# A change to a kernel

A Trainium2 kernel in raw Bass. Each change is traced through the code before it is run; then its result is given, and at the end why.

## The inputs

From the reference program:

~~~python
D_MODEL = 1024
BATCH = 1
SEQ = 256
DEPTH = 2
N_EVEN = (DEPTH + 1) // 2
N_ODD = DEPTH // 2
A_WIDTH = D_MODEL // 2
A_GROUP = 128
A_GROUPS = A_WIDTH // A_GROUP
A_CHUNK = 128
LN_EPS = 1e-5
B_WIDTH = D_MODEL // 2
B_HEAD = 64
B_HEADS = B_WIDTH // B_HEAD
LORA_W = 64
LORA_A = 64
LORA_G = 128
GN_EPS = 64e-5
SHIFT_W = 3 * B_WIDTH + LORA_W + LORA_A + LORA_G
EVEN_IN = 2 * A_WIDTH + SHIFT_W
C_HEAD = 64
C_HEADS = D_MODEL // C_HEAD
C_PATTERNS = ((128, 1), (512, 4), (2048, 16))
Q_BLOCK = 128
NEG_INF = -1e30
D_FF = 2816
CONV_WIDTH = 3
RMS_EPS = 1e-6
N_EVEN_2 = (DEPTH + 1) // 2
N_ODD_2 = DEPTH // 2
N_SUB = 3
FFN_RES = 0.5
D_FF_2 = ((8 * D_MODEL // 3 + 127) // 128) * 128
POOL_WINDOWS = (2, 4, 8, 16)
POOL_GROUPS = len(POOL_WINDOWS)
POOL_DIM = D_MODEL // 2
POOL_GROUP_DIM = POOL_DIM // POOL_GROUPS
D_SSM = D_MODEL
SSD_HEADDIM = 64
SSD_HEADS = D_SSM // SSD_HEADDIM
SSD_GROUPS = 2
D_STATE = 128
CONV_K = 4
CONV_DIM = D_SSM + 2 * SSD_GROUPS * D_STATE
def setup_inputs(seed=0):
    out = dict(first_inputs(seed))
    for name, value in second_inputs(seed + 1).items():
        if name != "x":
            out[name + "_2"] = value
    for name, value in third_inputs(seed + 2).items():
        if name != "x":
            out[name + "_3"] = value
    return out
def setup_inputs(seed=0):
    import zlib
    import numpy as np
    out = dict(_drawn_inputs(seed))
    spreads = {}
    factors = {'ev_ln_g': 5.213,
     'ev_ln_b': 4.75,
     'ev_b_s': 3.521,
     'ev_w2': 6.523,
     'ev_a0': 2.914,
     'ev_k_k': 8.0,
     'ev_k_a': 6.025,
     'ev_gn_g': 6.441,
     'ev_gn_b': 5.47,
     'od_norm': 8.0,
     'pool_scale_2': 5.388,
     'ssd_conv_b_2': 6.823,
     'ssd_d_2': 6.97,
     'ssd_norm_g_2': 3.486,
     'mla_q_norm_g_2': 8.0,
     'mla_kv_norm_g_2': 7.605,
     'gla_out_norm_3': 3.205,
     'conv_b_3': 4.033}
    for name, (base, spread) in spreads.items():
        noise = np.random.default_rng([zlib.crc32(name.encode()), seed]).standard_normal(out[name].shape)
        drawn = base * np.exp(spread * noise) if base else spread * noise
        out[name] = jnp.asarray(drawn.astype(out[name].dtype))
    for name, factor in factors.items():
        out[name] = (out[name] * factor).astype(out[name].dtype)
    return out
~~~

## The kernel

This version passes the check below. Parts that the changes do not touch are left out, as marked.

~~~python
from contextlib import ExitStack
import numpy as np
import concourse.bass as bass
from concourse import mybir
F32 = mybir.dt.float32
F32R = mybir.dt.float32r
I32 = mybir.dt.int32
ALU = mybir.AluOpType
ACT = mybir.ActivationFunctionType
P = 128
T = 256
NCH = T // P
D = 1024
KD = D // P
DFF = 2816
KF = DFF // P
TILES = 16
UNIT = TILES * P
SLOTS = 3
HALF_E = float(np.exp(-0.5))
# ... lines 21 to 27 left out
STAGES = ['ev', 'ffn0', 'dil', 'ffn1', 'fin1', 'ffn2', 'ssd', 'ffn3', 'ffn4', 'mla', 'ffn5', 'fin2', 'gla', 'ffn6', 'fin3']
BASE = {}
UNITS = 0
for _n, _k, _c in STREAM:
    BASE[_n] = UNITS
# ... lines 33 to 50 left out
CCOL = {}
# ... lines 52 to 56 left out
EPS_COL = {1e-6: 0, 1e-5: 1, 64e-5: 2}
# ... lines 58 to 75 left out
    bias = np.where(many > 0, np.log(np.maximum(many, 1)) * 8.0, -1e30)
    out["dil"] = np.concatenate([bias[:P, :P], bias[P:]], 1)
    bias = np.where(d >= 0, 0.0, -1e30)
# ... lines 79 to 88 left out
    out["ssd"] = np.concatenate([np.tile(cnt, (P, 1)), sel.reshape(P, -1)], 1)
# ... lines 90 to 109 left out
def three_blocks(nc, dram, out, counts):
    S = Steps(counts)
    stack = ExitStack()
    with stack:
        def sb(name, shape, dt=F32):
            return stack.enter_context(nc.sbuf_tensor(name, shape, dt))
        def sem(name):
            return stack.enter_context(nc.semaphore(name))
        ring = sb("ring", [P, SLOTS, UNIT])
        w_hi = sb("w_hi", [P, SLOTS, UNIT], F32R)
        w_lo = sb("w_lo", [P, SLOTS, UNIT], F32R)
        x = sb("x", [P, KD, T])
        hf = sb("hf", [P, KD, T])
        root = sb("root", [P, 3])
        rtok = sb("rtok", [P, 2])
        rms = sb("rms", [P, T])
        rstd = sb("rstd", [P, T])
        vec = sb("vec", [P, NVEC])
        const = sb("const", [P, NCONST])
        mod = sb("mod", [P, 144])
        modg = sb("modg", [P, 48])
# ... lines 131 to 133 left out
        with ExitStack() as over:
            zs = over.enter_context(nc.sbuf_tensor("zs", [P, 2, 2, T], F32))
            acc = over.enter_context(nc.sbuf_tensor("acc", [P, 2, 2, T], F32))
            sil = over.enter_context(nc.sbuf_tensor("sil", [P, 2, T], F32))
            gf = over.enter_context(nc.sbuf_tensor("gf", [P, 2, T], F32))
            g_hi = over.enter_context(nc.sbuf_tensor("g_hi", [P, KF, T], F32R))
            g_lo = over.enter_context(nc.sbuf_tensor("g_lo", [P, KF, T], F32R))
        with ExitStack() as over:
            over.enter_context(nc.sbuf_tensor("below", [P, mixed_size - 8 * T], F32))
            e_hi = over.enter_context(nc.sbuf_tensor("e_hi", [P, 4, T], F32R))
            e_lo = over.enter_context(nc.sbuf_tensor("e_lo", [P, 4, T], F32R))
        with ExitStack() as over:
            p_hi = over.enter_context(nc.sbuf_tensor("p_hi", [P, KD, T], F32R))
            over.enter_context(nc.sbuf_tensor("below_a", [P, T], F32))
            a_hi = over.enter_context(nc.sbuf_tensor("a_hi", [P, 4, T], F32R))
# ... lines 149 to 157 stand in the diff
        lo_ready = [sem(f"lo_ready{i}") for i in range(SLOTS)]
        z_free = sem("z_free")
        taps_done, silu_done, g_done = sem("taps_done"), sem("silu_done"), sem("g_done")
        ghi_done, glo_done = sem("ghi_done"), sem("glo_done")
# ... lines 162 to 167 left out
        def after(name):
            return steps[name.split(":")[0]], S.at(name)
        def step(name):
            S.mark(name)
            return steps[name.split(":")[0]], 1
# ... lines 173 to 176 left out
        def V(name, j=0, n=1):
            return vec[:, VCOL[name] + j:VCOL[name] + j + n]
# ... lines 179 to 182 left out
        def carve(off, *shape):
            n = int(np.prod(shape))
            assert off + n <= mixed_size, (off, shape)
            v = mix[:, off:off + n]
            if len(shape) == 1:
                return v
            names = "abcde"[:len(shape)]
            return v.rearrange(f"p ({' '.join(names)}) -> p {' '.join(names)}", **dict(zip(names[1:], shape[1:])))
        ones, ident, blk64, tri = C("ones"), C("ident"), C("blk64"), C("tri", 256)
        eps_at = {e: const[:, CCOL["eps"] + j:CCOL["eps"] + j + 1] for e, j in EPS_COL.items()}
# ... lines 193 to 202 left out
        def hi(act, n, i=0):
            if not isinstance(i, int) or n < UNITS:
                act.wait_ge(w_full[n % SLOTS], 16 * (n // SLOTS + 1) + i * 16)
                if n >= SLOTS:
                    act.wait_ge(unit_done, n - SLOTS + 1 + i * 3)
                act.activation(w_hi[:, n % SLOTS], ring[:, n % SLOTS], ACT.Copy).then_inc(hi_ready, 1)
        def lo(dve, n, i=0):
            if not isinstance(i, int) or n < UNITS:
                dve.wait_ge(hi_ready, n + 1 + i * 3)
                dve.tensor_tensor(w_lo[:, n % SLOTS], ring[:, n % SLOTS], w_hi[:, n % SLOTS],
                                  ALU.subtract).then_inc(lo_ready[n % SLOTS], 1)
# ... lines 214 to 221 left out
        def product(pe, o, w, a_hi, a_lo, first, last, **kw):
            pe.matmul(o, w[0], a_hi, start=first, stop=False, **kw)
            pe.matmul(o, w[0], a_lo, start=False, stop=False, **kw)
            return pe.matmul(o, w[1], a_hi, start=False, stop=last, **kw)
        def a_unit(pe, n, bank, i=0, blocks=2, ks=KD, parts=None):
            pe.wait_ge(lo_ready[n % SLOTS], n // SLOTS + 1 + i)
            s = n % SLOTS
            if parts:
# ... lines 230 to 236 left out
                for k in range(ks):
                    if k % 2 == 0:
                        pe.wait_ge(*after(f"dve:{parts}.lo{k // 2}"))
                    for b in range(2):
                        c, o = (2 * k + b) * P, ps[bank][:, b * T:(b + 1) * T]
                        done = pe.matmul(o, w_hi[:, s, c:c + P], h_lo[:, k], start=False, stop=b == 1 and k == ks - 1,
                                         skip_group_check=True)
# ... lines 244 to 263 left out
        def b_unit(pe, n, i, a_hi, a_lo, first, last, tag=None, far=False, banks=(2, 3, 4, 5)):
# ... lines 265 to 270 left out
            for kk, b in tiles:
                c = (8 * kk + b) * P
                done = product(pe, down_block(b, far, banks), (w_hi[:, s, c:c + P], w_lo[:, s, c:c + P]), a_hi(kk), a_lo(kk),
                               first and kk == 0 and (b % 2 == 0 or far and b == 7), last and kk == 1 and b % 2 == 1,
                               skip_group_check=True)
                if tag and kk == 1 and b in ((1, 3, 5, 6) if far else (1, 3, 5)):
                    done.then_inc(*step(f"pe:{tag}.b{b // 2}"))
            done.then_inc(unit_done, 1)
        def norm_act(act, tag, src, kb, size, eps, ready, shift=None, dst=0, split=True, between=None):
            norm_act_squares(act, tag, src, kb, eps, ready, dst)
            if between:
                between()
            norm_act_root(act, tag, size, eps)
            if split:
                norm_act_parts(act, tag, kb, shift, dst)
        def square_tiles(tag, kb):
            return [(0, 2), (2, 2), (4, 2), (6, 1), (7, 1)] if tag in STAGES else [(k, 2) for k in range(0, kb, 2)]
        def norm_act_squares(act, tag, src, kb, eps, ready, dst=0):
            for q, (k, n) in enumerate(square_tiles(tag, kb)):
                for w in ready(q):
                    act.wait_ge(*w)
# ... lines 292 to 297 stand in the diff
                           bias=eps_at[eps]).then_inc(*step(f"act:{tag}.rms"))
        def norm_act_parts(act, tag, kb, shift=None, dst=0):
            for k in range(kb):
                act.wait_ge(*after(f"dve:{tag}.h{k}"))
                src, dest = hf[:, dst + k], h_hi[:, dst + k]
                done = act.activation(dest, src, ACT.Copy) if shift is None else \
                    act.activation(dest, src, ACT.Identity, bias=shift(k))
                done.then_inc(*step(f"act:{tag}.hi{k}"))
        def norm_banks(tag):
            return (3, 5) if tag == "mla.kv" else (0, 7) if tag in STAGES else (6, 7)
        def norm_pool(pool, tag):
            for q in range(3):
                pool.wait_ge(*after(f"act:{tag}.sq{q}"))
                pool.tensor_tensor(hf[:, 2 * q], hf[:, 2 * q], hf[:, 2 * q + 1],
                                   ALU.add).then_inc(*step(f"pool:{tag}.pair{q}"))
# ... lines 313 to 315 left out
        def norm_pe(pe, tag, kb, dst=0):
            if tag not in STAGES:
                norm_pe_sums(pe, tag, kb, dst)
                norm_pe_over(pe, tag)
                return
            sums = ps[norm_banks(tag)[0]]
            for k, w in ((0, "pool:{}.pair0"), (2, "pool:{}.pair1"), (6, "act:{}.sq3"), (7, "act:{}.sq4"), (4, "pool:{}.pair2")):
                pe.wait_ge(*after(w.format(tag)))
                for c in range(NCH):
                    done = pe.matmul(sums[:, c:c + 1], hf[:, k, c * P:(c + 1) * P], ones[:, 0:1],
                                     start=k == 0 and c == 0, stop=k == 4 and c == 1, skip_group_check=True)
                if k == 0:
                    keep_warm(pe, 1)
            done.then_inc(*step(f"pe:{tag}.ss"))
            keep_warm(pe, 1)
            norm_pe_over(pe, tag)
            keep_warm(pe, 2)
# ... lines 333 to 341 left out
        def norm_pe_over(pe, tag):
            over = norm_banks(tag)[1]
# ... lines 344 to 347 left out
            done.then_inc(*step(f"pe:{tag}.over"))
        def norm_dve(dve, tag, src, kb, gain, shift=None, dst=0, split=True, to=None):
            norm_dve_root(dve, tag)
            norm_dve_parts(dve, tag, src, kb, gain, shift, dst, split, to)
        def norm_dve_root(dve, tag):
            dve.wait_ge(*after(f"act:{tag}.rms"))
            dve.reciprocal(rtok[:], root[:, 0:2]).then_inc(*step(f"dve:{tag}.rstd"))
        def norm_dve_parts(dve, tag, src, kb, gain, shift=None, dst=0, split=True, to=None):
            dve.wait_ge(*after(f"pe:{tag}.over"))
            rstd_over = ps[norm_banks(tag)[1]][:, 0:T]
            for k in range(kb):
                dve.scalar_tensor_tensor(out=hf[:, dst + k] if to is None else to[:, k], in0=src[:, k],
                                         scalar=gain(k), in1=rstd_over, op0=ALU.mult,
                                         op1=ALU.mult).then_inc(*step(f"dve:{tag}.h{k}"))
            for q in range(kb // 2 if split else 0):
                dve.wait_ge(*after(f"act:{tag}.hi{2 * q + 1}"))
                k = dst + 2 * q
                if shift is None:
                    done = dve.tensor_tensor(h_lo[:, k:k + 2], hf[:, k:k + 2], h_hi[:, k:k + 2], ALU.subtract)
                else:
                    for j in range(2):
# ... lines 369 to 378 stand in the diff
                    o = down_block(b, far)
                    if factor is None and n == 1:
                        done = dve.tensor_tensor(x[:, b], o, x[:, b], ALU.add)
                    elif factor is not None:
                        done = dve.scalar_tensor_tensor(out=x[:, b], in0=o, scalar=factor(b), in1=x[:, b],
                                                        op0=ALU.mult, op1=ALU.add)
                if factor is None and n == 2:
# ... lines 386 to 391 stand in the diff
            for l in range(count[name]):
                if waits[l]:
                    pe.wait_ge(*after(waits[l]))
                far = 2 * l >= KD
                end = l == count[name] - 1
                b_unit(pe, BASE[name] + l, 0, lambda kk: e_hi[:, 2 * l + kk - KD] if far else h_hi[:, (2 * l + kk + shift) % KD],
# ... lines 398 to 404 stand in the diff
                hi(act, BASE[name] + l + SLOTS)
        def b_stage_dve(dve, name, owed=0):
            for l in range(count[name] - owed):
# ... lines 408 to 421 left out
        def a_stage_pe(pe, name, parts, ch, by_token=0, half_last=False, ks=KD, before={}):
# ... lines 423 to 436 left out
        def a_stage_act(act, name, off, ch, tok=None, by_token=0, half_last=False, behind={}):
# ... lines 438 to 444 left out
            if half_last:
                n = b + ch - 1
                act.wait_ge(unit_done, n + 1)
                act.activation(mix[:, off + (ch - 1) * 512:off + (ch - 1) * 512 + T], ps[(n - b) % 3][:, 0:T],
                               ACT.Copy).then_inc(z_free, 1)
                hi(act, n + SLOTS)
            for l in range(ch, ch + by_token):
                act.wait_ge(unit_done, b + l + 1)
                act.activation(tok(l - ch), ps[l % 3][:].rearrange("p (c n) -> p c n", c=2),
                               ACT.Copy).then_inc(z_free, 1)
# ... lines 455 to 462 left out
                    behind[l]()
            dve.wait_ge(z_free, zbase[name] + count[name])
# ... lines 465 to 471 stand in the diff
            for b in range(2):
                done = dve.tensor_tensor_reduce(out=m_ring[:, j, b], in0=m_ring[:, j, b], in1=m_cs, scale=1.0, scalar=0.0,
                                                op0=ALU.mult, op1=ALU.add, accum_out=m_sum[:, 2 * j + b:2 * j + b + 1])
            done.then_inc(m_done, 1)
            if j == 1:
                dve.wait_ge(m_done, 2 * FFN_TURNS * f + 2 + i * 2)
                dve.tensor_tensor(mod[:, bass.ds(36 * f + i * 4, 4)], m_sum[:],
                                  vec[:, bass.ds(VCOL["mod_b_2"] + 36 * f + i * 4, 4)], ALU.add).then_inc(m_part, 1)
                dve.wait_ge(m_part, FFN_TURNS * f + 1 + i)
        def mod_gains(dve, l):
            for q in range(3):
                a, g = 72 * l + 24 * q, 24 * l + 8 * q
                dve.scalar_tensor_tensor(out=modg[:, g:g + 8], in0=mod[:, a + 8:a + 16], scalar=1.0,
                                         in1=V("norm_g_2", g, 8), op0=ALU.add, op1=ALU.mult)
# ... lines 486 to 491 stand in the diff
            up(2, b + 2, 0), up(3, b + 3, 0), down(0, b + 4, 0)
            turns = FFN_TURNS - 1
# ... lines 494 to 499 left out
        skew = nc.dram_tensor("bias_rows", (8, P, 384), F32, kind="Internal").ap()
        def ffn_pe(pe, name, parts):
# ... lines 502 to 513 stand in the diff
                       lambda kk: g_lo[:, 2 * j + kk] if isinstance(i, int) else g_lo[:, 2 * j + kk + 2 * i],
                       j == 0, j == 10, name if j == 10 else None, far=True)
            ffn_order(pe, name, up, down)
        def ffn_act(act, name):
            f = int(name[3:])
# ... lines 519 to 539 stand in the diff
                        hi(act, n + SLOTS, i)
                act.wait_ge(g_done, 22 * f + m + 1 + i * 2)
                dst = g_hi[:, m] if isinstance(i, int) else g_hi[:, m + 2 * i]
                act.activation(dst, gf[:, e], ACT.Copy).then_inc(ghi_done, 1)
                if m == KF - 1:
                    hi(act, n + SLOTS)
            def down(j, n, i):
                if j < 10:
                    hi(act, n + SLOTS, i)
                if j == 0 and name in ("ffn0", "ffn3"):
                    act.wait_ge(load_sem("c"), 16 if name == "ffn0" else 32)
                    act.activation(m_cs, m_cs, ACT.Silu).then_inc(*step(f"act:{name}.c"))
            ffn_order(act, name, up, down)
# ... lines 553 to 560 stand in the diff
                    dve.wait_ge(z_free, zbase[name] + m + 1 + i * 2)
                    for half in range(2):
                        dve.scalar_tensor_tensor(out=acc[:, e, half, 1:T], in0=zs[:, e, half, 0:T - 1],
                                                 scalar=vat("fcw" + name[3:], 44 + 22 * half + m + i * 2),
                                                 in1=acc[:, e, half, 1:T], op0=ALU.mult,
                                                 op1=ALU.add).then_inc(taps_done, 1)
                    for half in range(2):
                        dve.wait_ge(taps_done, k + half + 1 + i * 8)
                        dve.scalar_tensor_tensor(out=acc[:, e, half, 2:T], in0=zs[:, e, half, 0:T - 2],
# ... lines 570 to 576 stand in the diff
                    dve.wait_ge(glo_done, 22 * f + m - 1 + i * 2)
# ... lines 578 to 586 stand in the diff
                    mod_dve(dve, MODS[name], m - KF + 2, FFN_TURNS - 1)
                if name in dve_alone:
                    dve.wait_ge(ghi_done, 22 * f + m + 1 + i * 2)
                    dst, src = (g_lo[:, m], g_hi[:, m]) if isinstance(i, int) else (g_lo[:, m + 2 * i], g_hi[:, m + 2 * i])
                    dve.tensor_tensor(dst, gf[:, e], src, ALU.subtract).then_inc(glo_done, 1)
            def down(j, n, i):
                if name in dve_alone and j < 9:
# ... lines 594 to 599 stand in the diff
        def ffn_pool(pool, name):
            f = int(name[3:])
            def up(m, n, i):
                pool.wait_ge(ghi_done, 22 * f + m + 1 + i * 2)
                dst, src = (g_lo[:, m], g_hi[:, m]) if isinstance(i, int) else (g_lo[:, m + 2 * i], g_hi[:, m + 2 * i])
                pool.tensor_tensor(dst, gf[:, m % 2], src, ALU.subtract).then_inc(glo_done, 1)
# ... lines 606 to 609 left out
        def ffn_pool_owed(pool, n):
            if n < UNITS:
                pool.wait_ge(lo_ready[(n - 1) % SLOTS], (n - 1) // SLOTS + 1)
# ... lines 613 to 1045 left out
        def ev_dve(dve):
# ... lines 1047 to 1124 left out
            for j in range(2):
# ... lines 1126 to 1131 left out
                if j == 0:
                    dve.wait_ge(*after("dve:ev.shift"))
                dve.tensor_tensor(ev_oc[:, s], ev_oc[:, s], ev_bonus[:, s], ALU.add).then_inc(*step(f"dve:ev.ob{j}"))
                dve.wait_ge(*after(f"dve:ev.ob{j}"))
                dve.tensor_tensor(ev_yb[:, s], ev_oc[:, s], ev_g[:, s], ALU.mult).then_inc(*step(f"dve:ev.yb{j}"))
            for j in range(2):
                dve.wait_ge(*after(f"act:ev.ybhi{j}"))
                dve.tensor_tensor(h_lo[:, 4 + 2 * j:6 + 2 * j], ev_yb[:, 2 * j:2 * j + 2], h_hi[:, 4 + 2 * j:6 + 2 * j],
                                  ALU.subtract).then_inc(*step(f"dve:ev.yblo{j}"))
        x_in, vec_in, const_in = load_sem("x"), load_sem("vec"), load_sem("const")
        ffn_last = {n: BASE[n] + 32 for n in order if n.startswith("ffn")}
        def shift_of(i, s):
            return lambda k: mod[:, 72 * i + 24 * s + k:72 * i + 24 * s + k + 1]
        def gain_of(i, s):
# ... lines 1146 to 1151 stand in the diff
            "dil": (lambda k: V("od_norm", k), None, None),
            "ffn1": (lambda k: V("ff_norm1", k), None, None),
# ... lines 1154 to 1165 left out
        last_unit = dict(ffn_last)
        for a, b in (("ev", "ev_out"), ("dil", "od_out"), ("ssd", "ab_out"), ("mla", "mla_o"), ("gla", "mix_out")):
            if b in BASE:
                last_unit[a] = BASE[b] + count[b] - 1
# ... lines 1170 to 1179 stand in the diff
            ev_pe(pe)
            b_stage_pe(pe, "ev_out", ["dve:ev.yalo", None, "dve:ev.yblo0", "dve:ev.yblo1"], "ev")
# ... lines 1182 to 1274 left out
                        done = dve.tensor_tensor_reduce(out=att_rows(a, h, c), in0=scores_of(a, h)[c], in1=a["bias"](h, c),
                                                        scale=1.0, scalar=-3e38, op0=ALU.add, op1=ALU.max,
                                                        accum_out=a["st"][:, 0, h, c:c + 1])
# ... lines 1278 to 1296 left out
                dve.tensor_tensor(a["to"][1][:, 2 * j:2 * j + 2], bank(6 + j % 2, 2, T), a["to"][0][:, 2 * j:2 * j + 2],
                                  ALU.subtract).then_inc(*step(f"dve:{t}.lo{j}"))
# ... lines 1299 to 1308 left out
        dil = {
            "tag": "dil.att", "heads": 16, "scale": 0.125,
            "terms": lambda h: [(head_rows(dl_q, h), head_rows(dl_k, h))],
            "v": lambda h, s: dl_v[:, s, 64 * h:64 * h + 64],
            "bias": lambda h, c: dl_bias[:, 0:P] if c == 0 else dl_bias[:, P:3 * P],
            "pe_waits": [], "deep": 1, "to": (h_hi, h_lo), **att_places(6528),
# ... lines 1315 to 1327 left out
            dve.wait_ge(load_sem("dil"), 16)
# ... lines 1329 to 1341 left out
        mla = {
            "tag": "mla.att", "heads": 16, "scale": float(1 / np.sqrt(96)),
            "terms": lambda h: [(head_rows(ml_q, h), head_rows(ml_k, h)),
                                (ml_q[32 * (h % 4):32 * (h % 4) + 32, 8 + h // 4],
                                 ml_in[32 * (h % 4):32 * (h % 4) + 32, 8])],
            "v": lambda h, s: ml_v[:, s, 64 * h:64 * h + 64],
# ... lines 1348 to 1361 left out
            pe.wait_ge(load_sem("mla"), 32)
# ... lines 1363 to 1429 left out
            dve.wait_ge(load_sem("mla"), 32)
# ... lines 1431 to 1490 left out
            pool.wait_ge(load_sem("ssd"), 32)
# ... lines 1492 to 1580 left out
            pe.wait_ge(load_sem("ssd"), 32)
# ... lines 1582 to 1654 left out
            s = load_sem("ssd")
# ... lines 1656 to 1866 left out
                pe.wait_ge(load_sem("gla"), 48)
# ... lines 1868 to 1955 left out
            s = load_sem("gla")
# ... lines 1957 to 1961 left out
            act.dma_start(gl_bt, shifted).then_inc(load_sem("bias"), 16)
# ... lines 1963 to 2063 left out
            def scaled():
                dve.wait_ge(*after("dve:gla.gated"))
                for h in range(4):
                    if h % 2 == 0:
                        dve.wait_ge(*after(f"pe:gla.gover{h // 2}"))
                    s = slice(2 * h, 2 * h + 2)
                    dve.tensor_tensor(gl_r[:, s], gl_r[:, s], by_block(bank(6 + h // 2, 2, T)[:, h % 2], 2),
                                      ALU.mult).then_inc(*step(f"dve:gla.hn{h}"))
# ... lines 2072 to 2081 left out
                    dve.wait_ge(load_sem("bias"), 16)
# ... lines 2083 to 2110 left out
        with nc.Block() as block:
            @block.sync
            def _(sp):
# ... lines 2114 to 2132 left out
                for s, f in MODS.items():
# ... lines 2134 to 2144 left out
                    with sp.Fori(0, FFN_TURNS - 1, 1) as i:
                        for j in range(3):
                            n = b + 11 + j
                            sp.wait_ge(lo_ready[n % SLOTS], n // SLOTS + i)
# ... lines 2149 to 2161 left out
                sp.dma_start(out, src[:].rearrange("p k t -> p (k t)")).then_inc(stored, 16)
                sp.wait_ge(stored, 16)
            @block.tensor
# ... lines 2165 to 2171 stand in the diff
                        mixers["pe"][s](pe)
            @block.scalar
            def _(act):
# ... lines 2175 to 2182 stand in the diff
                    if s == "ev":
                        ev_act_loads(act)
# ... lines 2185 to 2189 left out
            def _(dve):
                dve.wait_ge(vec_in, 16)
# ... lines 2192 to 2202 stand in the diff
                    if s.startswith("ffn"):
                        ffn_dve(dve, s)
# ... lines 2205 to 2217 stand in the diff
                    if s.startswith("ffn"):
                        owed = last_unit[s] + 2
# ... lines 2220 to 2237 left out
def ffn_units(up, down):
    pairs = up.reshape(D, 2, KF, P).transpose(0, 2, 1, 3).reshape(D, 2 * DFF)
# ... lines 2240 to 2244 left out
def lay_out(a):
    at = {}
    def ev_in():
        w = a["ev_w_in"][0]
        u, v, r, k, val, lora = (w[:, c:d] for c, d in ((0, 512), (512, 1024), (1024, 1536), (1536, 2048), (2048, 2560),
# ... lines 2250 to 2349 left out
~~~

## The check

Each version is built for the chip and then run in the instruction-level simulator with its race detector on. The run must end, and the outputs must be finite and agree with the reference within bounds. A version can fail by a data race, a semaphore race, a deadlock, NaN or inf, wrong values, a read of memory that it has not written, or a refusal by the build. The simulator fills memory that was never written with NaN and refuses most reads of bytes that still belong to an earlier tile. The race detector takes semaphore waits and drains, with what follows from them, as order. Queue order serves between TensorE's matmuls and transposes, except in the row-tile case below; on another engine it does not order a compute instruction's write after an earlier compute instruction's read, whatever the distance. It also counts as data races, when nothing orders them, two engines on one PSUM bank and 32-partition quadrant, reads included; two matmuls from different row tiles of one tiling mode into one bank and quadrant; and two Pool instructions in which different Q7 cores both read or both write the same 16 partitions, the cores being counted from each operand's start partition. A wait on an engine's compute instruction covers its earlier compute instructions. Most reads of SBUF or PSUM bytes last written under another tensor's name are refused, padding included.

## Change 1, to the kernel above

~~~diff
--- before.py
+++ after.py
@@ -149,9 +149,14 @@
             a_lo = over.enter_context(nc.sbuf_tensor("a_lo", [P, 4, T], F32R))
             over.enter_context(nc.sbuf_tensor("below_p", [P, 10752 - 17 * T], F32))
             p_lo = over.enter_context(nc.sbuf_tensor("p_lo", [P, KD, T], F32R))
+        with ExitStack() as over:
+            over.enter_context(nc.sbuf_tensor("below_s", [P, 14336], F32))
+            s_hi = over.enter_context(nc.sbuf_tensor("s_hi", [P, KD, T + 2], F32R))
+            s_lo = over.enter_context(nc.sbuf_tensor("s_lo", [P, KD, T + 2], F32R))
         mix = sb("mix", [P, mixed_size])
         h_hi = sb("h_hi", [P, KD, T], F32R)
         h_lo = sb("h_lo", [P, KD, T], F32R)
+        fold = sb("fold", [P, 60])
         ps = [stack.enter_context(nc.psum_tensor(f"ps{i}", [P, 512], F32)) for i in range(8)]
         w_full = [sem(f"w_full{i}") for i in range(SLOTS)]
         hi_ready, unit_done = sem("hi_ready"), sem("unit_done")
@@ -292,6 +297,151 @@
                 act.activation(hf[:, dst + k:dst + k + n], src[:, k:k + n], ACT.Square).then_inc(*step(f"act:{tag}.sq{q}"))
                 if q == 0:
                     act.activation(root[:, 2:3], eps_at[eps], ACT.Sqrt)
+        LATE = ("ffn0", "ffn1", "ffn2", "ffn3", "ffn4", "ffn5", "ffn6")
+        FUSED = {"ffn2": "fin1"}
+        fin_gain = {"ffn2": "final_norm", "gla": "final_norm_g_2"}
+        at_fold = {"ffn2": 12, "gla": 36}
+        both = {t: fold[:, c:c + 8] for t, c in at_fold.items()}
+        gains_sq = {t: fold[:, c + 8:c + 24] for t, c in at_fold.items()}
+        shifted_at = {}
+        def late_columns(tag):
+            return T + 2 if shifted_at[tag] is not None else T
+        def late_out(tag, m, blk):
+            if shifted_at[tag] is not None:
+                return ps[2 + 2 * m + blk][:, 0:T + 2]
+            return ps[2 + m][:, blk * T:(blk + 1) * T]
+        def stage_ahead(tag):
+            p = STAGES[STAGES.index(tag) - 1]
+            return STAGES[STAGES.index(tag) - 2] if p in FUSED.values() else p
+        def late_first(tag):
+            return BASE[tag]
+        def late_act_squares(act, tag, gain, ready):
+            if shifted_at[tag] is not None:
+                a = shifted_at[tag]
+                act.wait_ge(*after(f"dve:mod{a // 72}"))
+                act.activation(s_hi[:, :, T], mod[:, a:a + 8], ACT.Copy)
+                act.activation(s_hi[:, :, T + 1], mod[:, a:a + 8], ACT.Copy).then_inc(*step(f"act:{tag}.shift"))
+            for q, (k, n) in enumerate(square_tiles(tag, KD)):
+                act.wait_ge(*ready(q)[0])
+                for j in range(k, k + n):
+                    act.activation(s_hi[:, j, 0:T], x[:, j], ACT.Identity,
+                                   scale=gain(j)).then_inc(*step(f"act:{tag}.s{j}"))
+                act.activation(hf[:, k:k + n], x[:, k:k + n], ACT.Square).then_inc(*step(f"act:{tag}.sq{q}"))
+                if q == 0:
+                    act.activation(root[:, 2:3], eps_at[1e-6], ACT.Sqrt)
+        def late_act(act, tag, gain, shift, ready):
+            b = late_first(tag)
+            late_act_squares(act, tag, gain, ready)
+            hi(act, b + 2)
+            if tag in FUSED:
+                act.wait_ge(*after(f"dve:{tag}.var"))
+                act.activation(root[:, 0:2], fold[:, 2:4], ACT.Sqrt, scale=1.0 / D).then_inc(*step(f"act:{tag}.rms"))
+                act.activation(fold[:, 4:6], late_sums(tag, 0), ACT.Sqrt, scale=1.0 / D,
+                               bias=eps_at[1e-6]).then_inc(*step(f"act:{tag}.rms1"))
+            else:
+                norm_act_root(act, tag, D, 1e-6)
+            hi(act, b + 3)
+            norm_act_parts(act, tag, KD, shift)
+            act.activation(rstd[:], ps[7][:, 0:T], ACT.Copy).then_inc(*step(f"act:{tag}.over"))
+            hi(act, b + 4)
+        def late_sums(tag, j):
+            return ps[0][:, 0:4].rearrange("p (c j) -> p j c", j=2)[:, j]
+        def late_pe(pe, tag):
+            b, cols, two_banks = late_first(tag), late_columns(tag), shifted_at[tag] is not None
+            s = b % SLOTS
+            pe.wait_ge(lo_ready[s], b // SLOTS + 1)
+            if two_banks:
+                pe.wait_ge(*after(f"dve:{stage_ahead(tag)}.res1"))
+            for k in range(KD):
+                pe.wait_ge(*after(f"act:{tag}.s{k}"))
+                for blk in range(2):
+                    c, o = (2 * k + blk) * P, late_out(tag, 0, blk)
+                    pe.matmul(o, w_hi[:, s, c:c + P], s_hi[:, k, 0:cols], start=k == 0 and (two_banks or blk == 0),
+                              stop=False, skip_group_check=True)
+                    pe.matmul(o, w_lo[:, s, c:c + P], s_hi[:, k, 0:cols], start=False, stop=False, skip_group_check=True)
+            for k in range(KD):
+                pe.wait_ge(*after(f"dve:{tag}.s{k}"))
+                for blk in range(2):
+                    c = (2 * k + blk) * P
+                    done = pe.matmul(late_out(tag, 0, blk), w_hi[:, s, c:c + P], s_lo[:, k, 0:cols], start=False,
+                                     stop=k == KD - 1 and (two_banks or blk == 1), skip_group_check=True)
+            done.then_inc(unit_done, 1)
+            if tag in FUSED:
+                for k in range(KD):
+                    if k % 2 == 0 or k == KD - 1:
+                        pe.wait_ge(*after(f"act:{tag}.sq{k // 2 + (k == KD - 1)}"))
+                    for c in range(NCH):
+                        done = pe.matmul(ps[0][:, 2 * c:2 * c + 2], hf[:, k, c * P:(c + 1) * P],
+                                         gains_sq[tag][:, 2 * k:2 * k + 2], start=k == 0 and c == 0,
+                                         stop=k == KD - 1 and c == 1, skip_group_check=True)
+            else:
+                for k, w in ((6, "act:{}.sq3"), (7, "act:{}.sq4"), (0, "pool:{}.sum")):
+                    pe.wait_ge(*after(w.format(tag)))
+                    for c in range(NCH):
+                        done = pe.matmul(ps[0][:, c:c + 1], hf[:, k, c * P:(c + 1) * P], ones[:, 0:1],
+                                         start=k == 6 and c == 0, stop=k == 0 and c == 1, skip_group_check=True)
+            done.then_inc(*step(f"pe:{tag}.ss"))
+            n, s = b + 1, (b + 1) % SLOTS
+            pe.wait_ge(lo_ready[s], n // SLOTS + 1)
+            for blk in range(2):
+                for k in range(KD):
+                    c = (2 * k + blk) * P
+                    done = product(pe, late_out(tag, 1, blk), (w_hi[:, s, c:c + P], w_lo[:, s, c:c + P]), s_hi[:, k, 0:cols],
+                                   s_lo[:, k, 0:cols], k == 0 and (two_banks or blk == 0),
+                                   k == KD - 1 and (two_banks or blk == 1), skip_group_check=True)
+                    if blk == 0 and k == 3:
+                        late_pe_over(pe, tag)
+            done.then_inc(unit_done, 1)
+        def late_pe_over(pe, tag):
+            pe.wait_ge(*after(f"dve:{tag}.rstd"))
+            for c in range(NCH):
+                done = pe.matmul(ps[7][:, c * P:(c + 1) * P], rtok[:, c:c + 1].broadcast_to([P, P]), ident,
+                                 start=c == 0, stop=c == 1 and tag not in FUSED, skip_group_check=True)
+            if tag in FUSED:
+                for c in range(NCH):
+                    done = pe.matmul(ps[7][:, T + c * P:T + (c + 1) * P], fold[:, 6 + c:7 + c].broadcast_to([P, P]), ident,
+                                     start=False, stop=c == 1, skip_group_check=True)
+            done.then_inc(*step(f"pe:{tag}.over"))
+        def late_dve_lows(dve, tag, gain, q):
+            k, n = square_tiles(tag, KD)[q]
+            if q == 0 and shifted_at[tag] is not None:
+                a = shifted_at[tag]
+                dve.wait_ge(*after(f"act:{tag}.shift"))
+                for col in (T, T + 1):
+                    dve.tensor_tensor(s_lo[:, :, col], mod[:, a:a + 8], s_hi[:, :, col], ALU.subtract)
+            for j in range(k, k + n):
+                dve.wait_ge(*after(f"act:{tag}.s{j}"))
+                dve.scalar_tensor_tensor(out=s_lo[:, j, 0:T], in0=x[:, j], scalar=gain(j), in1=s_hi[:, j, 0:T],
+                                         op0=ALU.mult, op1=ALU.subtract).then_inc(*step(f"dve:{tag}.s{j}"))
+        def late_dve(dve, tag, gain, shift):
+            b = late_first(tag)
+            lo(dve, b + 2)
+            if tag in FUSED:
+                dve.wait_ge(*after(f"pe:{tag}.ss"))
+                dve.tensor_scalar(fold[:, 0:2], late_sums(tag, 0), 1e-6, D * 1e-12, ALU.mult,
+                                  ALU.add).then_inc(*step(f"dve:{tag}.var1"))
+                dve.wait_ge(*after(f"dve:{tag}.var1"))
+                dve.tensor_tensor(fold[:, 2:4], late_sums(tag, 1), fold[:, 0:2], ALU.add).then_inc(*step(f"dve:{tag}.var"))
+                dve.wait_ge(*after(f"act:{tag}.rms1"))
+                dve.reciprocal(fold[:, 6:8], fold[:, 4:6])
+            norm_dve_root(dve, tag)
+            norm_dve_parts(dve, tag, x, KD, gain, shift)
+        def late_dve_rescale(dve, tag, j):
+            for k in (2 * j, 2 * j + 1):
+                done = dve.scalar_tensor_tensor(out=x[:, k], in0=x[:, k], scalar=V(fin_gain[tag], k), in1=ps[7][:, T:2 * T],
+                                                op0=ALU.mult, op1=ALU.mult)
+            if j == 3:
+                done.then_inc(*step(f"dve:{tag}.source"))
+        def late_pool(pool, tag):
+            b = late_first(tag)
+            if tag not in FUSED:
+                norm_pool(pool, tag)
+                pool.wait_ge(*after(f"pool:{tag}.pair1"))
+                pool.tensor_tensor(hf[:, 0], hf[:, 0], hf[:, 2], ALU.add).then_inc(*step(f"pool:{tag}.four"))
+                pool.wait_ge(*after(f"pool:{tag}.four"))
+                pool.tensor_tensor(hf[:, 0], hf[:, 0], hf[:, 4], ALU.add).then_inc(*step(f"pool:{tag}.sum"))
+            lo(pool, b + 3)
+            lo(pool, b + 4)
         def norm_act_root(act, tag, size, eps):
             act.wait_ge(*after(f"pe:{tag}.ss"))
             act.activation(root[:, 0:2], ps[norm_banks(tag)[0]][:, 0:2], ACT.Sqrt, scale=1.0 / size,
@@ -369,10 +519,12 @@
                         done = dve.scalar_tensor_tensor(out=h_lo[:, k + j], in0=hf[:, k + j], scalar=shift(k + j),
                                                         in1=h_hi[:, k + j], op0=ALU.add, op1=ALU.subtract)
                 done.then_inc(*step(f"dve:{tag}.lo{q}"))
-        def residual_dve(dve, tag, last_unit, factor=None, between=None):
+        def residual_dve(dve, tag, last_unit, factor=None, between=None, lows=None):
             for q, (k, n) in enumerate(square_tiles(tag, KD)):
                 if q == 1 and between is not None:
                     lo_half(dve, between, 0)
+                if q > 1 and lows is not None:
+                    lows(q - 2)
                 far = tag.startswith("ffn")
                 dve.wait_ge(*(after(f"pe:{tag}.b{q}") if q < 3 + far else (unit_done, last_unit + 1)))
                 for b in range(k, k + n):
@@ -386,6 +538,9 @@
                     done = dve.tensor_tensor(x[:, k:k + 2], ps[2 + q][:].rearrange("p (a b) -> p a b", a=2),
                                              x[:, k:k + 2], ALU.add)
                 done.then_inc(*step(f"dve:{tag}.res{q}"))
+            if lows is not None:
+                lows(3)
+                lows(4)
             if between is not None:
                 lo_half(dve, between, 1)
         def b_stage_pe(pe, name, waits, tag, shift=0):
@@ -398,7 +553,7 @@
                        lambda kk: e_lo[:, 2 * l + kk - KD] if far else h_lo[:, (2 * l + kk + shift) % KD],
                        l == 0, end, tag if end else None)
         def between_of(s):
-            n = last_unit[s] + (1 if s.startswith("ffn") else 2)
+            n = last_unit[s] + (1 if s.startswith("ffn") and not next_late(s) else 2)
             return n if n < UNITS else None
         def b_stage_act(act, name, owed=0):
             for l in range(count[name] - owed):
@@ -465,7 +620,7 @@
         MODS = {"ffn0": 0, "ffn1": 1, "ffn2": 2, "ffn3": 3}
         FFN_TURNS = 9
         m_ring = carve(14336, 2, 2, D)
-        m_cs = carve(18432, D)
+        m_cs = carve(18464, D)
         m_sum = sb("m_sum", [P, 4])
         def mod_dve(dve, f, j, i):
             dve.wait_ge(m_full[j], 16 * (FFN_TURNS * f + 1) + i * 16)
@@ -486,6 +641,14 @@
                 done = dve.tensor_scalar(modr[:, g:g + 8], mod[:, a + 16:a + 24], 1.0 if q == 1 else 0.5, None, ALU.mult)
             done.then_inc(*step(f"dve:mod{l}"))
             dve.wait_ge(*after(f"dve:mod{l}"))
+            if l == 0:
+                dve.tensor_tensor(both["ffn2"], V("final_norm", 0, 8), modg[:, 0:8], ALU.mult).then_inc(*step("dve:mod.both"))
+                dve.wait_ge(*after("dve:mod.both"))
+        def next_late(name):
+            i = STAGES.index(name) + 1
+            if STAGES[i] in FUSED.values():
+                i += 1
+            return STAGES[i] if STAGES[i] in LATE else None
         def ffn_order(eng, name, up, down):
             b = BASE[name]
             up(0, b, 0), up(1, b + 1, 0)
@@ -502,12 +665,14 @@
             f = int(name[3:])
             conv = name in conv_ffns
             def up(m, n, i):
-                if m >= 2:
+                if m < 2:
+                    return
+                if m >= 4:
                     if conv:
                         pe.wait_ge(z_free, zbase[name] + m - 1 + i * 2)
                     else:
                         pe.wait_ge(g_done, 22 * f + m - 1 + i * 2)
-                a_unit(pe, n, m % 2, i, parts=parts if m == 0 else None)
+                a_unit(pe, n, m % 2, i, parts=parts if m == 2 else None)
             def down(j, n, i):
                 pe.wait_ge(glo_done, 22 * f + 2 * j + 2 + i * 2)
                 b_unit(pe, n, i, lambda kk: g_hi[:, 2 * j + kk] if isinstance(i, int) else g_hi[:, 2 * j + kk + 2 * i],
@@ -519,21 +684,28 @@
             conv = name in conv_ffns
             def up(m, n, i):
                 e = m % 2
-                act.wait_ge(unit_done, n + 1 + i * 3)
+                if m < 2:
+                    act.wait_ge(*after(f"dve:{name}.z{m}"))
+                else:
+                    act.wait_ge(unit_done, n + 1 + i * 3)
                 if conv:
                     c = nconv[name]
                     if 22 * c + m >= 2:
                         act.wait_ge(taps_done, 4 * (22 * c + m - 1) + i * 8)
-                    act.activation(zs[:, e], ps[e][:].rearrange("p (a b) -> p a b", a=2), ACT.Copy)
+                    if m >= 2:
+                        act.activation(zs[:, e], ps[e][:].rearrange("p (a b) -> p a b", a=2), ACT.Copy)
                     for half in range(2):
-                        done = act.activation(acc[:, e, half], ps[e][:, half * T:(half + 1) * T], ACT.Identity,
+                        done = act.activation(acc[:, e, half], zs[:, e, half] if m < 2 else ps[e][:, half * T:(half + 1) * T],
+                                              ACT.Identity,
                                               scale=vat("fcw" + name[3:], 88 + 22 * half + m + i * 2),
                                               bias=vat("fcb" + name[3:], 22 * half + m + i * 2))
                     done.then_inc(z_free, 1)
-                    if m < KF - 1:
+                    if 2 <= m < KF - 1:
                         hi(act, n + SLOTS, i)
                     act.wait_ge(taps_done, 4 * (22 * c + m + 1) + i * 8)
                     act.activation(sil[:, e], acc[:, e, 0], ACT.Silu).then_inc(silu_done, 1)
+                elif m < 2:
+                    act.activation(sil[:, e], sil[:, e], ACT.Silu, bias=fold[:, 8 + 2 * m:9 + 2 * m]).then_inc(silu_done, 1)
                 else:
                     act.activation(sil[:, e], ps[e][:, 0:T], ACT.Silu).then_inc(silu_done, 1)
                     if m < KF - 1:
@@ -553,8 +725,27 @@
         def ffn_dve(dve, name):
             f = int(name[3:])
             conv = name in conv_ffns
+            def scaled(m):
+                dve.wait_ge(unit_done, BASE[name] + m + 1)
+                over = rstd[:]
+                dve.wait_ge(*after(f"act:{name}.over"))
+                if conv:
+                    for half in range(2):
+                        done = dve.tensor_tensor(zs[:, m, half], late_out(name, m, half), over, ALU.mult)
+                    done.then_inc(*step(f"dve:{name}.z{m}"))
+                    return
+                if 22 * f + m >= 2:
+                    dve.wait_ge(glo_done, 22 * f + m - 1)
+                for half in range(2):
+                    dve.tensor_scalar(fold[:, 8 + 2 * m + half:9 + 2 * m + half], late_out(name, m, half)[:, T:T + 1], 1.0, None,
+                                      ALU.mult)
+                dve.tensor_tensor(sil[:, m], late_out(name, m, 0)[:, 0:T], over, ALU.mult).then_inc(*step(f"dve:{name}.z{m}"))
+                dve.tensor_tensor(gf[:, m], late_out(name, m, 1)[:, 0:T], over, ALU.mult).then_inc(*step(f"dve:{name}.v{m}"))
             def up(m, n, i):
                 e = m % 2
+                if m == 0:
+                    scaled(0)
+                    scaled(1)
                 if conv:
                     c = nconv[name]
                     k = 4 * (22 * c + m)
@@ -570,7 +761,7 @@
                                                  scalar=vat("fcw" + name[3:], 22 * half + m + i * 2),
                                                  in1=acc[:, e, half, 2:T], op0=ALU.mult,
                                                  op1=ALU.add).then_inc(taps_done, 1)
-                if m % 2 == 0:
+                if m % 2 == 0 and m >= 2:
                     lo(dve, n + SLOTS, i)
                 dve.wait_ge(silu_done, 22 * f + m + 1 + i * 2)
                 if 22 * f + m >= 2:
@@ -578,9 +769,16 @@
                 if conv:
                     dve.wait_ge(taps_done, k + 4 + i * 8)
                 val = acc[:, e, 1] if conv else ps[e][:, T:2 * T]
-                dve.tensor_tensor(gf[:, e], val, sil[:, e], ALU.mult).then_inc(g_done, 1)
-                if m % 2 == 1 and m < KF - 1:
+                if m < 2 and not conv:
+                    dve.wait_ge(*after(f"dve:{name}.v{m}"))
+                    dve.scalar_tensor_tensor(out=gf[:, e], in0=gf[:, e], scalar=fold[:, 9 + 2 * m:10 + 2 * m], in1=sil[:, e],
+                                             op0=ALU.add, op1=ALU.mult).then_inc(g_done, 1)
+                else:
+                    dve.tensor_tensor(gf[:, e], val, sil[:, e], ALU.mult).then_inc(g_done, 1)
+                if m % 2 == 1 and 2 <= m < KF - 1:
                     lo(dve, n + SLOTS, i)
+                if name in FUSED and m in (2, 3, KF - 2, KF - 1) and isinstance(i, int):
+                    late_dve_rescale(dve, name, m - 2 if m < 4 else m - KF + 4)
                 if name in MODS and not isinstance(i, int):
                     mod_dve(dve, MODS[name], m - 4, i)
                 elif name in MODS and m >= KF - 2:
@@ -594,6 +792,8 @@
                     lo(dve, n + SLOTS, i)
                 if j == 0 and name in ("ffn0", "ffn3"):
                     dve.wait_ge(*after(f"act:{name}.c"))
+                if j == 10 and next_late(name):
+                    lo(dve, n + 1)
                 if j == 10 and name in ("ffn1", "ffn3"):
                     mod_gains(dve, MODS[name] // 2)
             ffn_order(dve, name, up, down)
@@ -1146,6 +1346,9 @@
             return lambda k: modg[:, 24 * i + 8 * s + k:24 * i + 8 * s + k + 1]
         def factor_of(i, s):
             return lambda b: modr[:, 24 * i + 8 * s + b:24 * i + 8 * s + b + 1]
+        shifted_at.update({"ffn2": 0, "ssd": 24, "ffn3": 48, "ffn4": 72, "mla": 96, "ffn5": 120})
+        for n in ("ffn0", "dil", "ffn1", "gla", "ffn6"):
+            shifted_at[n] = None
         norm_of = {
             "ev": (lambda k: V("ev_norm", k), None, None),
             "ffn0": (lambda k: V("ff_norm0", k), None, None),
@@ -1170,10 +1373,12 @@
         mixers = {
             "pe": {}, "act": {}, "dve": {}, "pool": {},
         }
+        def gain_at(s):
+            return (lambda k: both[s][:, k:k + 1]) if s in FUSED else norm_of[s][0]
         def source_ready(i):
             if i == 0:
                 return lambda q: [(x_in, 16), (vec_in, 16), (const_in, 16)]
-            p = STAGES[i - 1]
+            p = stage_ahead(STAGES[i])
             return lambda q: [after(f"dve:{p}.h{(1, 3, 5, 6, 7)[q]}") if p.startswith("fin") else after(f"dve:{p}.res{q}")]
         def ev_all_pe(pe):
             ev_pe_early(pe)
@@ -2165,7 +2370,12 @@
             def _(pe):
                 pe.wait_ge(const_in, 16)
                 for i, s in enumerate(STAGES):
-                    norm_pe(pe, s, KD)
+                    if s in FUSED.values():
+                        continue
+                    if s in LATE:
+                        late_pe(pe, s)
+                    else:
+                        norm_pe(pe, s, KD)
                     if s.startswith("ffn"):
                         ffn_pe(pe, s, s)
                     elif s in mixers["pe"]:
@@ -2175,8 +2385,14 @@
                 act.wait_ge(const_in, 16)
                 owed = None
                 for i, s in enumerate(STAGES):
-                    norm_act(act, s, x, KD, D, 1e-6, source_ready(i), shift=norm_of[s][1],
-                             split=not s.startswith("fin"), between=(lambda: hi(act, 0)) if i == 0 else None)
+                    if s in FUSED.values():
+                        continue
+                    if s in LATE:
+                        late_act(act, s, gain_at(s), norm_of[s][1], source_ready(i))
+                        owed = None
+                    else:
+                        norm_act(act, s, x, KD, D, 1e-6, source_ready(i), shift=norm_of[s][1],
+                                 split=not s.startswith("fin"), between=(lambda: hi(act, 0)) if i == 0 else None)
                     for n in ([1, 2] if i == 0 else [owed] if owed else []):
                         hi(act, n)
                     owed = None if s.startswith("fin") else last_unit[s] + SLOTS
@@ -2192,11 +2408,22 @@
                 dve.tensor_scalar(omu[:], V("ev_mu", 0, 14), -1.0, 1.0, ALU.mult, ALU.add)
                 dve.tensor_scalar(omka[:], V("ev_k_a", 0, 4), -1.0, 1.0, ALU.mult,
                                   ALU.add).then_inc(*step("dve:ev.omu"))
+                dve.tensor_tensor(both["gla"], V("final_norm_g_2", 0, 8), V("norm_mix_3", 0, 8), ALU.mult)
+                for t, g in fin_gain.items():
+                    pairs = gains_sq[t].rearrange("p (k j) -> p j k", j=2)
+                    dve.tensor_tensor(pairs[:, 0], ones[:, 0:8], ones[:, 0:8], ALU.mult)
+                    dve.tensor_tensor(pairs[:, 1], V(g, 0, 8), V(g, 0, 8), ALU.mult)
                 owed = None
                 lo(dve, 0)
                 for i, s in enumerate(STAGES):
-                    norm_dve(dve, s, x, KD, norm_of[s][0], shift=norm_of[s][1], split=not s.startswith("fin"),
-                             to=x if s.startswith("fin") and s != "fin3" else None)
+                    if s in FUSED.values():
+                        continue
+                    if s in LATE:
+                        late_dve(dve, s, gain_at(s), norm_of[s][1])
+                        owed = None
+                    else:
+                        norm_dve(dve, s, x, KD, norm_of[s][0], shift=norm_of[s][1], split=not s.startswith("fin"),
+                                 to=x if s.startswith("fin") and s != "fin3" else None)
                     for n in ([1, 2] if i == 0 else [owed] if owed else []):
                         lo(dve, n)
                     owed = None if s.startswith("fin") else last_unit[s] + SLOTS
@@ -2205,13 +2432,21 @@
                     elif s in mixers["dve"]:
                         mixers["dve"][s](dve)
                     if not s.startswith("fin"):
-                        residual_dve(dve, s, last_unit[s], norm_of[s][2], between_of(s))
+                        t = next_late(s)
+                        residual_dve(dve, s, last_unit[s], norm_of[s][2], between_of(s),
+                                     (lambda q, t=t: late_dve_lows(dve, t, gain_at(t), q)) if t else None)
             @block.gpsimd
             def _(pool):
                 pool.wait_ge(const_in, 16)
                 owed = None
                 for s in STAGES:
-                    norm_pool(pool, s)
+                    if s in FUSED.values():
+                        continue
+                    if s in LATE:
+                        late_pool(pool, s)
+                        owed = None
+                    else:
+                        norm_pool(pool, s)
                     if owed and not s.startswith("fin"):
                         ffn_pool_owed(pool, owed)
                         owed = None
~~~

### Trace

1. The hunks, in order.
- Tensors: `s_hi`, `s_lo` [P, 8, 258] aliased at word 14336 of the mix area, and a new `fold` [P, 60].
- A block of `late_*` functions: banks 2 to 5 for the first two up units, bank 0 for sums, bank 7 for the spread reciprocal; steps `s{j}`, `shift`, `over`, `var1`, `var`, `rms1`, `four`, `sum`.
- `residual_dve` takes `lows`; `between_of` uses +2 after an FFN followed by a late stage.
- `m_cs` moves from 18432 to 18464.
- `mod_gains` writes `both["ffn2"]`; `next_late` is added.
- `ffn_pe`, `ffn_act`, `ffn_dve`: units m = 0, 1 become special, and their `hi`/`lo` calls move.
- `shifted_at`, `gain_at` and `source_ready` are filled or altered.
- The engine programs skip `fin1` and call the late functions; the vector prologue writes `both["gla"]` and both `gains_sq`.

2. Weight slots. An FFN has units b to b+32, and the next starts at b' = b+33. On ScalarE, `if j < 10: hi(act, n + SLOTS, i)` reaches n = b+31, that is b'+1. `late_act` then does b'+2, b'+3, b'+4, and up m=2 (n = b'+2) does b'+5. For the low parts, `lo(dve, n + 1)` at j=10 does b', `between_of` does b'+1, `late_dve` does b'+2 and `late_pool` does b'+3 and b'+4. Up m=2 and m=3 do b'+5 and b'+6. Pool's earlier debt `last_unit[s] + 2` is cancelled by `owed = None`. No unit appears twice or is missed in this chain.

3. Can the late chain deadlock? VectorE's `lows(0)` waits for `s0`, `s1`; ScalarE produces them after `res0`, which VectorE has already issued. `lows(4)` follows `res4`. `hi(act, b + 4)` waits for `unit_done` b+2, the second late unit. That unit contains `late_pe_over`, which needs `dve:rstd`, which needs `act:rms`, issued earlier on ScalarE. `act:over` needs `pe:over`, not the end of the unit. No cycle shows.

4. Banks. With two columns added, unit m=0 uses banks 2 and 3 and m=1 uses 4 and 5. `pe.wait_ge(*after(f"dve:{stage_ahead(tag)}.res1"))` covers residual blocks 0 to 3. Before m=1 the PE has waited for `dve:{tag}.s7`, which follows `res4`, so banks 4 and 5 are read out. Each output is 258 fp32, inside one 512-word bank. `down(0)` waits for `glo_done` 22 * f + 2, after VectorE's reads of both units.
- Bank 7: ScalarE's `rstd` copy follows `norm_act_parts`, which waited for `h7`; VectorE rereads bank 7 only after `act:{name}.over`.
- Bank 0 for ffn2: VectorE reads for `var1` and `var`, ScalarE's `rms1` read follows its wait on `var`. These are ordered.

5. The fused norm. S0 uses ones and S1 uses the squared gain. The root is of (S1 + 1e-6·S0 + D·1e-12)/D, which is the product of the two RMS denominators. Rescales run at m = 2, 3, 20, 21, giving j = 0, 1, 2, 3, so every block of `x` is rescaled once. Whether `down_block(7, far)` touches bank 7 is left out.

6. `fold` columns: 0:2, 2:4, 4:6, 6:8 for the norm, 8:12 for shift products, 12:20 and 20:36 for ffn2, 36:44 and 44:60 for gla. They do not overlap and end at 60. The `fold[:, 6:8]` write precedes `dve:rstd`, on which the PE waits. The `fold[:, 8..11]` writes precede `z{m}` and `v{m}`, on which their readers wait.

7. `m_ring` is `carve(14336, 2, 2, D)`, words 14336 to 18431, while `s_hi` and `s_lo` cover 14336 to 18463. `m_cs` was moved past them, `m_ring` was not. The sync program is unchanged. Is the first `m_ring` load of ffn2 held until the PE has finished unit b+1? The lines before `sp.Fori(0, FFN_TURNS - 1, 1)` are left out, so this stays an open risk.

8. New reads in the vector prologue. Who writes `ones`, and is that write awaited? `ones` is `C("ones")`, part of `const`, filled by the load with semaphore `const_in`. The other three engine programs that read it begin with `pe.wait_ge(const_in, 16)`, `act.wait_ge(const_in, 16)` and `pool.wait_ge(const_in, 16)`. VectorE begins with `dve.wait_ge(vec_in, 16)` alone, and by the line numbers (2191, then 2192) the `omu` instruction follows directly.

9. Added after `omka` is `dve.tensor_tensor(pairs[:, 0], ones[:, 0:8], ones[:, 0:8], ALU.mult)`. Between the `vec_in` wait and this line only `omu`, `omka` and `both["gla"]` stand, none with a wait. Could `vec_in` imply the constants? They are different semaphores: `x_in, vec_in, const_in = load_sem("x"), load_sem("vec"), load_sem("const")`, and `source_ready(0)` waits for all three. The Trainium skill's page "DMA: Bandwidth & Descriptors" says that completion is not FIFO per issuing engine and that only the full increment shows that all data has landed. So neither queue order nor the vector load's semaphore orders the constant load's write before this read. The previous vector prologue reads only `vec` here, and so needed no such wait. The other operands added, `V("final_norm_g_2", 0, 8)`, `V("norm_mix_3", 0, 8)` and `V(g, 0, 8)`, lie in `vec` and are covered.

10. Does anything later repair it? VectorE's `lo(dve, 0)` waits on `hi_ready`, which follows ScalarE's `const_in` wait, but it is issued after both `ones` reads. The load of `const` and this read are therefore unordered on every schedule. If the constants also land later than the vectors, the read meets unfilled bytes. If they land earlier, the values are right and only the order is missing.

11. Ranking. The unordered read of `ones` against the constant load comes at the very start and rests on printed lines; the overlap of `m_ring` with the new operands is a second possible race of the same kind. Slot counts, banks and the fused algebra close. The issue order of the two loads is left out: an order forced between them would save the read, and unfilled bytes would show it as another symptom. The forecast is a data race on `const`.

Verdict before the run: it fails with a data race (chance of passing: 14 in 100).

### Result

The version passed the check.

## Why change 1 passed

A near version failed with a data race:

~~~text
PsumBankConflict: PSUM bank conflict (core 0): PE WRITE(ps3) and the earlier DVE READ(ps3) both use PSUM bank 3, partitions 0-31, and nothing orders them: the earlier instruction is DVE instruction #900 and engine PE is only synchronized with DVE instructions through #898.
Prior Instruction I-15553 : DVE TensorTensor wait:S[pe_steps]>=137 out=[dt.float32@x_set+512:[[2048, 128], [1, 512]]] in=[dt.float32@ps3_set:[[512, 128], [1, 512]], dt.float32@x_set+512:[[2048, 128], [1, 512]]] op=AluOpType.add  update:S[dve_steps]++1
[cut]
~~~

From that version to this one:

~~~diff
--- before.py
+++ after.py
@@ -311,4 +311,7 @@
                 return ps[2 + 2 * m + blk][:, 0:T + 2]
             return ps[2 + m][:, blk * T:(blk + 1) * T]
+        def stage_ahead(tag):
+            p = STAGES[STAGES.index(tag) - 1]
+            return STAGES[STAGES.index(tag) - 2] if p in FUSED.values() else p
         def late_first(tag):
             return BASE[tag]
@@ -348,4 +351,6 @@
             s = b % SLOTS
             pe.wait_ge(lo_ready[s], b // SLOTS + 1)
+            if two_banks:
+                pe.wait_ge(*after(f"dve:{stage_ahead(tag)}.res1"))
             for k in range(KD):
                 pe.wait_ge(*after(f"act:{tag}.s{k}"))
@@ -1374,7 +1379,5 @@
             if i == 0:
                 return lambda q: [(x_in, 16), (vec_in, 16), (const_in, 16)]
-            p = STAGES[i - 1]
-            if p in FUSED.values():
-                p = STAGES[i - 2]
+            p = stage_ahead(STAGES[i])
             return lambda q: [after(f"dve:{p}.h{(1, 3, 5, 6, 7)[q]}") if p.startswith("fin") else after(f"dve:{p}.res{q}")]
         def ev_all_pe(pe):
~~~

The place where the near version breaks is PSUM bank 3 at the start of a shifted late stage. There `late_out` returns `ps[2 + 2 * m + blk]`, so unit m=0 writes banks 2 and 3 at once. The preceding residual reads `ps[2 + q]`: blocks 0 and 1 come from bank 2, blocks 2 and 3 from bank 3.

The PE's wait on `act:{tag}.s0` reaches only `res0`, because ScalarE's first tiles wait for `ready(0)`. Without more, bank 3 is written while `res1` may still be reading it. `pe.wait_ge(*after(f"dve:{stage_ahead(tag)}.res1"))` closes this. Banks 4 and 5 wait for m=1, after `dve:{tag}.s7`, which follows `res4`.

The near version lacks exactly that wait. Its message names PE WRITE(ps3) against DVE #900, the add from `ps3_set` into `x_set+512`, that is blocks 2 and 3. PE was synchronized only through #898, likely `res0`. The stage is likely ffn2 after ffn1, whose factor is None.

The deciding rule is the check's bank rule, also on the PSUM page: two engines on one bank and quadrant need an order, reads included. Unshifted stages put unit 0 in bank 2 alone, so they need only `res0`.

On a chip. No chip run of this version is shown, and a pass in the simulator leaves that open.

The trace in hindsight. Steps 9 to 11 went wrong; step 8 only reads printed lines, and reads them rightly. Step 9 ruled out any order between the constant load and the read of `ones`. From `dve.wait_ge(vec_in, 16)` standing alone, step 10 concluded that the load of `const` and the read of `ones` are "unordered on every schedule". Only VectorE's side was examined. How the two loads are issued, and what `load_sem` returns, was assumed rather than established. Step 11 said that the finding "rests on printed lines", yet itself conceded that the issue order of the loads is left out and that an order forced between them would save the read, which contradicts "every schedule". That concession in the trace's own text should have kept this an open risk, not the ranked finding. The pass shows the checker found no such race; what orders the load before the read is not in the printed lines.

Step 7's `m_ring` overlap was rightly left open: `s_hi` and `s_lo` do cover words 14336 to 18463. The passing version has the overlap in space, but no race was reported.

Step 4 did find the decisive wait and closed the bank question correctly. Step 11 counted the banks as closed, and the forecast failed on the unproved race alone.

To carry over. When a change spreads one unit's output from one PSUM bank over two, check that the matmul engine waits for the last reader of each bank, not only of the first. A missing wait at the consumer is an open risk, not a certain race, until the producer's ordering is known.
